# A change to a kernel

A Trainium2 kernel in raw Bass. Each change is traced through the code before it is run; then its result is given, and at the end why.

## The inputs

From the reference program:

~~~python
D_MODEL = 1024
BATCH = 1
SEQ = 1024
DEPTH = 2
DEC_BATCH = 8
DEC_SEQ = 8
PAST_LEN = 1024
PAGE_SIZE = 128
HEAD_DIM = 64
N_EVEN = (DEPTH + 1) // 2
N_ODD = DEPTH // 2
NSA_HEADS = 8
NSA_KV = 2
NSA_REP = NSA_HEADS // NSA_KV
CMP_STRIDE = 16
CMP_BLOCK = 2 * CMP_STRIDE
CMP_HIDDEN = 2 * HEAD_DIM
SEL_BLOCK = 64
N_SELECT = 16
WINDOW = 512
Q_BLOCK = 128
ROPE_DIM = HEAD_DIM // 4
ROPE_THETA = 500000.0
RWKV_HEADS = 8
RWKV_WIDTH = RWKV_HEADS * HEAD_DIM
LORA_W = 64
LORA_A = 64
LORA_G = 128
RWKV_GN_EPS = 64e-5
GLA_HEADS = 4
GLA_DK = D_MODEL // 2 // GLA_HEADS
GLA_DV = D_MODEL // GLA_HEADS
GLA_RANK = 16
GLA_TAU = 16.0
GLA_CHUNK = 64
D_FF = ((8 * D_MODEL // 3 + 255) // 256) * 256
NSA_Q = NSA_HEADS * HEAD_DIM
NSA_KVW = 3 * 2 * NSA_KV * HEAD_DIM
NSA_IN = NSA_Q + NSA_KVW + 3 * NSA_HEADS
RWKV_IN = 3 * RWKV_WIDTH + LORA_W + LORA_A + LORA_G
EVEN_IN = NSA_IN + RWKV_IN
MIX_WIDTH = NSA_Q + RWKV_WIDTH
GLA_KW = GLA_HEADS * GLA_DK
GLA_VW = GLA_HEADS * GLA_DV
~~~

The reference program's inputs, by name, type and shape:

~~~text
x_prompt: float32 [1, 1024, 1024]
x_sample: float32 [8, 8, 1024]
cache_nsa_kv: float32 [1, 80, 128, 4, 2, 64]
cache_nsa_win: float32 [1, 8, 512, 2, 2, 64]
state_rwkv: float32 [1, 8, 8, 64, 64]
state_rwkv_shift: float32 [1, 8, 1792]
state_gla: float32 [1, 8, 4, 128, 256]
page_table: int32 [8, 8]
norm_mix: float32 [2, 1024]
norm_ffn: float32 [2, 1024]
w_in_even: float32 [1, 1024, 3096]
nsa_qnorm: float32 [1, 64]
nsa_knorm: float32 [1, 3, 64]
cmp_w1: float32 [1, 2, 32, 64, 128]
cmp_w2: float32 [1, 2, 128, 64]
cmp_pe: float32 [1, 2, 32, 64]
rwkv_mu: float32 [1, 1792]
rwkv_w0: float32 [1, 512]
rwkv_wB: float32 [1, 64, 512]
rwkv_a0: float32 [1, 512]
rwkv_aB: float32 [1, 64, 512]
rwkv_gB: float32 [1, 128, 512]
rwkv_kk: float32 [1, 512]
rwkv_ka: float32 [1, 512]
rwkv_rk: float32 [1, 8, 64]
rwkv_ln_w: float32 [1, 512]
rwkv_ln_b: float32 [1, 512]
w_out_even: float32 [1, 1024, 1024]
w_in_odd: float32 [1, 1024, 3088]
gla_gate_up: float32 [1, 16, 512]
gla_gate_b: float32 [1, 512]
gla_norm: float32 [1, 256]
w_out_odd: float32 [1, 1024, 1024]
ffn_gate: float32 [2, 1024, 2816]
ffn_up: float32 [2, 1024, 2816]
ffn_down: float32 [2, 2816, 1024]
~~~

## The kernel

This version passes the check below. Parts that the changes do not touch are left out, as marked.

~~~python
from contextlib import ExitStack
import numpy as np
import concourse.bass as bass
from concourse import mybir
F32 = mybir.dt.float32
F32R = mybir.dt.float32r
I32 = mybir.dt.int32
BF16 = mybir.dt.bfloat16
ALU = mybir.AluOpType
ACT = mybir.ActivationFunctionType
AX = mybir.AxisListType.X
ds = bass.ds
# ... lines 13 to 38 left out
        "ones": np.ones((P, P)),
        "upto": (c64 >= t64) * 1.0,
        "upto8": (c64 >= t64) * same8 * 1.0,
        "bcol": np.broadcast_to((np.arange(8)[:, None] == c64[0][None, :] // 8) * 1.0, (P, 8, 64)),
        "brow": (t64 // 8 == np.arange(8)[None, :]) * 1.0,
        "scan": np.broadcast_to(np.where(np.arange(TOK) < NP, np.arange(TOK) % 64, np.arange(TOK) % 8)[None, :] != 0, (P, TOK)) * 1.0,
        "blk": (i[:, None] // 64 == i[None, :] // 64) * 1.0,
        "causal": np.where(i[None, :] <= i[:, None], 0.0, NEG),
        "window": np.where(i[None, :] > i[:, None], 0.0, NEG),
        "cmpmask": np.where(16 * np.arange(NCMP)[None, None, :] + 31 <= (i[:, None] + 128 * np.arange(8)[None, :])[:, :, None], 0.0, NEG),
        "seen": (i[:, None] >= 31) * 1.0,
        "id2": (t64 == c64) * 1.0,
        "below": (c64 < t64) * 1.0,
        "above": (c64 > t64) * 1.0,
        "below8": (c64 < t64) * same8 * 1.0,
        "above8": (c64 > t64) * same8 * 1.0,
        "smask": np.where(np.arange(8)[None, :] <= i[:, None] % 8, 0.0, NEG),
        "swmask": np.where(np.arange(8)[None, :] > i[:, None] % 8, 0.0, NEG),
        "selmap": ((16 * i[:, None] <= 64 * np.arange(NSEL)[None, :] + 63) & (16 * i[:, None] + 31 >= 64 * np.arange(NSEL)[None, :]) & (i[:, None] < NCMP)) * 1.0,
        "samerow": ((i[:, None] // 32 == i[None, :] // 32) & (i[:, None] % 8 == i[None, :] % 8)) * 1.0,
        "blkid": np.broadcast_to(np.arange(NSEL)[None, :] * 1.0, (P, NSEL)),
    }
    half = 8
    inv = (np.float32(500000.0) ** (-np.arange(half, dtype=np.float32) / np.float32(half))).astype(np.float32)
    pos = np.concatenate([np.arange(NP), 1024 + np.arange(NS) % SS, np.zeros(64)]).astype(np.float32)
    ang = pos[:, None] * inv[None, :]
    rope = np.concatenate([np.cos(ang), np.sin(ang)], axis=1).reshape(9, P, 16).transpose(1, 0, 2)
    parts["rope"] = rope
    return {k: np.ascontiguousarray(v, dtype=np.float32) for k, v in parts.items()}
GLA_CONST = ("ident", "ones", "upto", "upto8", "bcol", "brow", "scan")
PARAMS = (("mix", 16), ("ffn", 16), ("mu", 14), ("w0", 4), ("a0", 4), ("kk", 4), ("ka", 4), ("rk", 4),
          ("lnw", 4), ("lnb", 4), ("gb", 4), ("gn", 2), ("eps", 1), ("gneps", 1))
def names(**items):
    return type("Names", (), items)()
def spare_products(pe, out, left, right, n):
    for _ in range(n):
        pe.matmul(out, left, right, start=True, stop=True)
class Counted:
    def __init__(self, sem):
        self.sem = sem
        self.waited = {}
    def mark(self, instruction):
        instruction.then_inc(self.sem, 1)
    def next(self, engine, n=1):
        who = str(engine.engine)
        self.waited[who] = self.waited.get(who, 0) + n
        engine.wait_ge(self.sem, self.waited[who])
class Signal(Counted):
    def __init__(self, nc, ctx, name):
        Counted.__init__(self, ctx.enter_context(nc.semaphore(name)))
def signals(nc, ctx, prefix, listed):
    return names(**{n: Signal(nc, ctx, prefix + n) for n in listed.split()})
def allocate(nc, ctx):
    sb = lambda name, shape: ctx.enter_context(nc.sbuf_tensor(name, shape, F32))
    sem = lambda n: ctx.enter_context(nc.semaphore(n))
    param = sb("param", [P, sum(n for _, n in PARAMS)])
    col, at = {}, 0
    for name, n in PARAMS:
        col[name] = param[:, at:at + n]
        at += n
    with ExitStack() as whole:
        resid = whole.enter_context(nc.sbuf_tensor("resid", [P, KT, TOK], F32))
    low = ctx.enter_context(nc.sbuf_tensor("resid_low", [P, KT, TOK], F32R))
    g = names(nc=nc, param=param, col=col, resid=resid, resid_low=low, mean=sb("mean", [P, P]))
    g.next_sum = g.next_square = None
    g.norm_signals = signals(nc, ctx, "norm_", "squares mean_ready root_ready next_squared next_summed normed")
    g.const_here = sem("const_here")
    g.window_copied, g.resid_stored = sem("window_copied"), sem("resid_stored")
    g.acts_here = [sem(f"acts_here{i}") for i in range(KT)]
    g.x_here, g.param_here = [sem(f"x_here{c}") for c in range(3)], sem("param_here")
    g.out_sems = names(**{n: sem("wo_" + n) for n in ("here0", "here1")})
    g.ps = ctx.enter_context(nc.psum_tensor("ps", [P, 8, 512], F32))
    return g
def allocate_mixer(g, ctx, shapes):
    sb = lambda name, shape: ctx.enter_context(g.nc.sbuf_tensor(name, shape, F32))
    layer = g.layer
    const = sb(f"const{layer}", [P, sum(int(np.prod(s[1:])) for s in shapes.values())])
    items, at = {}, 0
    for name, s in shapes.items():
        n = int(np.prod(s[1:]))
        v = const[:, at:at + n]
        items[name] = v.rearrange("p (a b) -> p a b", b=s[2]) if len(s) == 3 else v
        at += n
    with ExitStack() as whole:
        act = whole.enter_context(g.nc.sbuf_tensor(f"act{layer}", [P, KT, TOK], F32))
    act_high = None
    if layer == 0:
        ctx.enter_context(g.nc.sbuf_tensor("act_place", [P, KT, TOK], F32))
    else:
        act_high = ctx.enter_context(g.nc.sbuf_tensor("act_high", [P, KT, TOK], F32R))
    m = names(nc=g.nc, next_sum=g.next_sum, next_square=g.next_square, const=const, resid_low=g.resid_low, resid_stored=g.resid_stored, spilled=g.spilled, out_here=(g.out_sems.here0, g.out_sems.here1), col=g.col, resid=g.resid, mean=g.mean, ps=g.ps, norm_signals=g.norm_signals,
              const_here=g.const_here, acts_here=g.acts_here, x_here=g.x_here, param_here=g.param_here, layer=layer, act=act, act_high=act_high, shapes=shapes, **items)
    return m
def load_inputs(g, d):
    nc = g.nc
    with nc.Block() as block:
        @block.sync
        def _(sp):
            for c, (o, n) in enumerate(CH):
                sp.dma_start(g.resid[:, :, o:o + n], d.x[:, :, o:o + n]).then_inc(g.x_here[c], 16)
                if c == 0:
                    sp.dma_start(g.param[:, :], d.param).then_inc(g.param_here, 16)
        @block.gpsimd
        def _(pool):
            pool.memset(g.mean[:, :], 1.0 / D)
HALF = TOK // 2
CHUNK = HALF // 2
OUT_ORDER = (0, 4, 1, 5, 2, 6, 3, 7)
PAIRS = FT // 2
SUBS = ((0, 4), (4, 4), (8, 3))
ZONES = ((0, 1, 2, 3), (0, 1, 2, 3), (0, 2, 3))
UNITS = 2 * PAIRS + 4 * len(SUBS)
DOWN_ORDER = ((1, 3, 2, 0), (0, 1, 2, 3), (0, 1, 2, 3))
PARKED = (0, 4, 1, 5, 6, 7)
A_BANK, B_BANK, D_BANK, C_BANK = 0, 2, 4, 6
MEAN_BANKS = (2, 3, 4)
FF_SEMS = "early high both " \
          "hi lo done out squared sq_added rest_ready sums_ready summed sum_high sum_low prod " \
          "out_a1 out_b out_d out_a2 out_c1 out_a3 out_c2 scaled silu_done hid_done hid_turned hid_stored turn_stored"
FF_ROWS = dict(set_high=7, set_low=7, set_here=7, raw_here=2, quarter_high=2, quarter_low=2, parked=2, back=4, resid_here=4)
def feed_forward_signals(nc, ctx):
    sem = lambda n: ctx.enter_context(nc.semaphore("ff_" + n))
    one = {n: sem(n) for n in FF_SEMS.split()}
    return names(**one, **{n: [sem(f"{n}{i}") for i in range(m)] for n, m in FF_ROWS.items()})
def clear_signals(pool, ids):
    for i in ids:
        if i - 1 not in ids:
            pool.sem_clear(range(i, next(z for z in range(i, 257) if z not in ids)))
def output_and_feed_forward(g, layer, act_in, waiting, held, w_out, gain, w_gate, w_up, w_down, hid, const_size, resid_from, resid_to, win_to, win_from):
    nc = g.nc
    name = f"ff{layer}_"
    so, norm, ps = g.out_sems, g.norm_signals, g.ps
    with ExitStack() as ctx:
        def at(n, offset, shape, dt=F32):
            with ExitStack() as own:
                if offset:
                    own.enter_context(nc.sbuf_tensor(f"{name}{n}_before", [P, offset], F32))
                return own.enter_context(nc.sbuf_tensor(name + n, shape, dt))
        if layer == 0:
            o = const_size + KT * TOK
            g.next_sum, g.next_square = at("next_sum", o, [P, TOK]), at("next_square", o + TOK, [P, TOK])
            other_square = at("other_square", o - TOK, [P, TOK])
            assert o - TOK >= 14 * HALF and o + 2 * TOK <= 28 * HALF
        zone = 14 * HALF
        sets = [at(f"sets{i}", 2 * zone * i, [P, 2, 2, 7, HALF], F32R) for i in range(2)]
        sets_raw = [at(f"sets_raw{i}", 2 * zone * i, [P, 2, 2, 7, HALF], F32) for i in range(2)]
        places = [2 * zone + TOK * i for i in range(2 * KT)]
        for_high, for_low = places[0:4] + places[7:11], places[11:16] + places[4:7]
        ah = [at(f"mix_high{k}", for_high[k], [P, TOK], F32R) for k in range(KT)]
        al = [at(f"mix_low{k}", for_low[k], [P, TOK], F32R) for k in range(KT)]
        sums = at("sums", 4 * zone, [P, 4, 4, P])
        o = 2 * zone + 2 * KT * TOK
        raw = at("raw", o, [P, 2, KT, P])
        o += 2 * KT * P
        qh = [at(f"quarter_high{f}", o + 2 * KT * P * f, [P, KT // (f + 1), P], F32R) for f in range(2)]
        ql = [at(f"quarter_low{f}", o + (KT * P, 5 * KT * P // 2)[f], [P, KT // (f + 1), P], F32R) for f in range(2)]
        o += 3 * KT * P
        sh, sl = at("sum_high", o, [P, 4, 4, P], F32R), at("sum_low", o + 16 * P, [P, 4, 4, P], F32R)
        wh = [at(f"wh{i}", o + 2 * KT * P * i, [P, KT, P], F32R) for i in range(2)]
        wl, w = ([at(f"{n}{i}", o + 2 * KT * P * i + KT * P, [P, KT, P], dt) for i in range(2)] for n, dt in (("wl", F32R), ("w", F32)))
        o += 4 * KT * P
        sqsum, sq_rest = at("sqsum", o, [P, TOK]), at("sq_rest", o + TOK, [P, NS])
        early_rest, early_diff = at("early_rest", o + TOK + NS, [P, HALF]), at("early_diff", o + TOK + NS + HALF, [P, HALF])
        last_square = sums[:, :, :, :].rearrange("p a k m -> p (a k m)")[:, 0:TOK]
        rs = sqsum
        gates, ups, turned = g.resid[:, 0:2, :], g.resid[:, 4:6, :], g.resid[:, 6:8, :]
        turned, last_turned = (x.rearrange("p a (b n) -> p (a b) n", b=2) for x in (turned, gates))
        turned_of = lambda i: last_turned if i == PAIRS - 1 else turned
        part = lambda x, a, z, v, s: x[a // 2][:, a % 2:a % 2 + z - a, v, s, :]
        set_raw = lambda j, s: sets_raw[j // 2][:, j % 2, 1, s, :]
        set_of = lambda j, v, s: sets[j // 2][:, j % 2, v, s, :]
        quarter = lambda x, i: x[:, i // 2, HALF * (i % 2):HALF * (i % 2) + HALF]
        half = lambda t, i: g.resid[:, t, HALF * i:HALF * i + HALF]
        first_sums = [quarter(gates, i)[:, 0:4 * P].rearrange("p (k m) -> p k m", k=4) for i in (0, 2, 1, 3)]
        sum_of = lambda n, i: (sums[:, i, 0:len(zones(n)), :] if n else first_sums[i])
        in_banks = lambda x: x.rearrange("p (c n) -> p c n", c=2)
        from_bank = lambda bank: ps[:, bank:bank + 2, 0:CHUNK]
        fs = g.ff_sems
        early, high, both = (Counted(x) for x in (fs.early, fs.high, fs.both))
        hi, lo, done, out = fs.hi, fs.lo, fs.done, fs.out
        squared, sq_added, rest_ready, sums_ready = fs.squared, fs.sq_added, fs.rest_ready, fs.sums_ready
        set_high, set_low, set_here = fs.set_high, fs.set_low, fs.set_here
        raw_here, quarter_high, quarter_low = fs.raw_here, fs.quarter_high, fs.quarter_low
        summed, sum_high, sum_low, prod = fs.summed, fs.sum_high, fs.sum_low, fs.prod
        out_a1, out_b, out_d, out_a2 = fs.out_a1, fs.out_b, fs.out_d, fs.out_a2
        out_c1, out_a3, out_c2 = fs.out_c1, fs.out_a3, fs.out_c2
        scaled, silu_done = fs.scaled, fs.silu_done
        hid_done, hid_turned, hid_stored, turn_stored = fs.hid_done, fs.hid_turned, fs.hid_stored, fs.turn_stored
        parked, back, resid_here = fs.parked, fs.back, fs.resid_here
        loaded = lambda i: held[i] if layer == 1 and i < 2 else w[i % 2]
        here = (so.here0, so.here1)
        first_ready, third_ready = (1, 3, 5, 7), (2, 4, 6, 8)
        def kind(n):
            return ("gate", "up")[n % 2] if n < 2 * PAIRS else "down"
        def sub(n):
            return (n - 2 * PAIRS) // 4
        def zones(n):
            return range(4) if kind(n) != "down" else ZONES[sub(n)]
        def down_pair(n):
            return DOWN_ORDER[sub(n)][(n - 2 * PAIRS) % 4]
        def opens(n):
            return 2 * PAIRS <= n < UNITS and (n - 2 * PAIRS) % 4 == 0
        def half_of(n, x, i):
            k = len(zones(n))
            return x[:, i:2 * k:2, :] if kind(n) == "down" else x[:, k * i:k * i + k, :]
        def block_sum(j, s):
            if j == 2:
                return early_rest[:, :] if s == 6 else quarter(ups, s - 2)
            return early_diff[:, :] if (j, s) == (3, 4) else set_raw(j, s)
        def direct(n, f):
            x = raw[:, f, 0:2 * len(zones(n)), :]
            return x if f == 0 else half_of(n, raw[:, f, :, :], 1)
# ... lines 251 to 256 stand in the diff
                sp.dma_start(w[i % 2][:, :, :], w_out[OUT_ORDER[i]]).then_inc(here[i % 2], 16)
            def load_resid(q):
                for t in OUT_ORDER[2 * q:2 * q + 2]:
                    sp.dma_start(g.resid[:, t, :], resid_from[:, t, :]).then_inc(resid_here[q], 16)
            def park(i):
                t = OUT_ORDER[i]
# ... lines 263 to 279 stand in the diff
                sp.dma_start(hid[i, 6], ups[:, 1, HALF:TOK]).then_inc(hid_stored, 16)
            def store_turned(i):
                sp.wait_ge(hid_turned, i + 1)
                sp.dma_start(hid[i, 2:6].rearrange("s p n -> p s n"), turned_of(i)).then_inc(turn_stored, 16)
            def load_set(p, s):
                first, k = SUBS[p]
                sp.wait_ge(prod, 7 * (2 * PAIRS + 4 * p - 1) + s + 1)
                if s == 0:
                    sp.wait_ge(hid_stored, 32 * (first + k))
                    sp.wait_ge(turn_stored, 16 * (first + k))
                for x, (a, z) in enumerate(zone_parts(p)):
                    i = first + (a if p < 2 else x)
                    sp.dma_start(part(sets_raw, a, z, 1, s), hid[i:i + z - a, s].rearrange("j p n -> p j n")).then_inc(set_here[s], 16)
            def bring_back(q):
                t = 2 * DOWN_ORDER[0][q]
                sp.dma_start(g.resid[:, t:t + 2, :], g.parked[:, t:t + 2, :]).then_inc(back[q], 16)
            if layer == 0:
                load_out(0)
                for k in range(4, KT):
                    sp.dma_start(act_in[:, k, :], waiting[:, k - 4, :]).then_inc(g.acts_here[k], 16)
                    if k == 5:
# ... lines 301 to 307 stand in the diff
                sp.wait_ge(done, i - 1)
                load_out(i)
                park(i - 2)
# ... lines 311 to 318 stand in the diff
                if 2 <= n < 2 * PAIRS and kind(n - 1) == "up" or n == 2 * PAIRS + 1:
                    store_hidden(n // 2 - 1)
                if n >= 2 and kind(n) == "gate":
                    store_turned(n // 2 - 1)
                if n == 2 * PAIRS + 2:
                    sp.wait_ge(hid_turned, PAIRS)
                    sp.wait_ge(hid_stored, 32 * PAIRS)
                    bring_back(2)
                    store_turned(PAIRS - 1)
                if n == 2 * PAIRS + 3:
                    sp.wait_ge(turn_stored, 16 * PAIRS)
                    bring_back(3)
                if opens(n + 1):
                    for s in range(7):
                        load_set(sub(n + 1), s)
                if layer == 0 and 1 <= n <= NB:
                    sp.dma_start(win_to[n - 1], win_from[n - 1, 8:512, :]).then_inc(g.window_copied, 16)
            for n in range(UNITS - 4, UNITS):
                for f, ready in ((1, out_a3), (0, out_c2)):
                    t = 2 * down_pair(n) + f
                    sp.wait_ge(ready, n + 1)
                    sp.dma_start(resid_to[:, t, :], g.resid[:, t, :]).then_inc(g.resid_stored, 16)
        @block.gpsimd
        def _(pool):
            def low_out(i):
                pool.wait_ge(hi, i + 1)
                k = 2 if i == 0 else 0
                if k:
                    early.mark(pool.tensor_tensor(wl[0][:, 0:k, :], loaded(0)[:, 0:k, :], wh[0][:, 0:k, :].bitcast(F32), ALU.subtract))
# ... lines 348 to 355 stand in the diff
                for x, (u, v) in enumerate(((wh, ah), (wl, ah), (wh, al))):
                    for c, (o, m) in enumerate(CH):
                        mm = pe.matmul(ps[:, 3 * (i % 2) + c, 0:m], u[i % 2][:, k, :], v[k][:, o:o + m],
                                       start=(k == 0 and x == 0), stop=(k == KT - 1 and x == 2))
                return mm
            def product(n, q, bank, left_high, left_low, first=True, of=None):
                of = range(len(zones(n))) if of is None else of
                if opens(n):
                    pe.wait_ge(set_low[q], 4 + sub(n) + 1)
                for j in of:
                    z = zones(n)[j]
                    if n == 0:
                        pe.wait_ge(set_low[q], j + 1)
                    for x, (u, v) in enumerate(((left_high, 0), (left_low, 0), (left_high, 1))):
                        for c in range(2):
                            mm = pe.matmul(ps[:, bank + c, 0:CHUNK], u[:, j, :], set_of(z, v, q)[:, CHUNK * c:CHUNK * c + CHUNK],
                                           start=(first and j == 0 and x == 0), stop=(j == len(zones(n)) - 1 and x == 2), skip_group_check=True)
                if j == len(zones(n)) - 1:
                    mm.then_inc(prod, 1)
            def squares_summed():
                pe.wait_ge(sq_added, KT - 1)
                pe.wait_ge(out_b, 1)
                pe.wait_ge(out_d, 1)
                for bank, (o, m) in zip(MEAN_BANKS, CH):
                    pe.matmul(ps[:, bank, 0:m], g.mean[:, :], sqsum[:, o:o + m], start=True, stop=True).then_inc(norm.mean_ready.sem, 1)
            spare_products(pe, ps[:, 7, 0:256], g.mean[:, :], act_in[:, 7 * layer, 0:256], 5)
            for i in range(KT):
                if i == 0:
                    early.next(pe)
                else:
                    pe.wait_ge(lo, i + 1)
                if i >= 2:
                    pe.wait_ge(out, i - 1)
                for k in range(KT):
                    if i == 0:
                        both.next(pe)
                        if k == 2:
                            pe.wait_ge(lo, 1)
                    mm = output_products(i, k)
                mm.then_inc(done, 1)
            for n in range(UNITS):
                k = len(zones(n))
                a11, a12 = ((half_of(n, qh[0], i), half_of(n, ql[0], i)) for i in range(2))
                a22 = (qh[1], ql[1])
                pe.wait_ge(quarter_low[0], n + 1)
                if n == 0:
                    pe.wait_ge(out, KT - 1)
                    product(n, 0, A_BANK, *a11, of=(0, 1))
                    pe.wait_ge(out, KT)
                    product(n, 1, B_BANK, *a12, of=(0, 1))
                    pe.wait_ge(quarter_low[1], 1)
                    product(n, 2, D_BANK, *a22, of=(0, 1))
                    product(n, 0, A_BANK, *a11, of=(2, 3))
                    product(n, 1, B_BANK, *a12, of=(2, 3))
                    product(n, 2, D_BANK, *a22, of=(2, 3))
                else:
                    pe.wait_ge(out_a3, n)
                    product(n, 0, A_BANK, *a11)
                    pe.wait_ge(out_b, n)
                    if n == 1:
                        pe.wait_ge(norm.root_ready.sem, 3 * g.norms + 3)
                    product(n, 1, B_BANK, *a12)
                    pe.wait_ge(quarter_low[1], n + 1)
                    pe.wait_ge(out_d, n)
# ... lines 420 to 438 left out
        def _(act):
            def high_out(i):
                act.wait_ge(here[i % 2], 16 * (layer * KT // 2 + i // 2 + 1))
# ... lines 442 to 459 left out
            def opening(j, s):
                if s < 2:
                    t = j + 4 * s
                    act.activation(set_of(j, 0, s), half(t, 0), ACT.Copy, scale=gain[:, t:t + 1]).then_inc(set_high[s], 1)
# ... lines 464 to 467 left out
                act.activation(set_of(j, 0, s), block_sum(j, s), ACT.Copy, scale=scale).then_inc(set_high[s], 1)
            def next_set(p, s):
                act.wait_ge(set_here[s], 32 * (p + 1))
                for a, z in zone_parts(p):
                    act.activation(part(sets, a, z, 0, s), part(sets_raw, a, z, 1, s), ACT.Copy).then_inc(set_high[s], 1)
            def high_quarters(n, f):
                act.wait_ge(raw_here[f], 16 * (n + 1))
# ... lines 475 to 477 left out
                act.activation(qh[f][:, 0:x.shape[1], :], x, ACT.Copy).then_inc(quarter_high[f], 1)
            def high_sum(n, i):
                act.wait_ge(summed, n + 1)
# ... lines 481 to 483 left out
            def moved(n, q, bank, i, signal):
                if kind(n) != "down":
# ... lines 486 to 488 left out
                    to = quarter(gates if kind(n) == "gate" else ups, i)
# ... lines 490 to 503 left out
            def freed(n):
                if n == 0:
                    act.wait_ge(parked[0], 64)
                elif kind(n) == "gate":
# ... lines 508 to 511 left out
            begun = 3 if layer == 0 else 2
            for k in range(begun):
                if layer == 1:
# ... lines 515 to 517 left out
            for k in range(begun, KT):
                if layer == 0 and k >= 4:
                    act.wait_ge(g.acts_here[k], 16)
                if layer == 1 and k < 6:
# ... lines 522 to 578 left out
            for n in range(1, UNITS):
                high_sum(n, 3)
                if opens(n):
                    next_set(sub(n), 4)
# ... lines 583 to 587 left out
                if layer == 0 and n > UNITS - 4:
                    next_square(2 * (n - UNITS + 3), out_c2, n - 1)
                if opens(n):
                    next_set(sub(n), 5)
                if n + 1 < UNITS:
                    high_quarters(n + 1, 0)
                moved(n, 2, D_BANK, 2, out_d)
                if opens(n):
                    next_set(sub(n), 6)
                if n + 1 < UNITS:
                    high_quarters(n + 1, 1)
                if layer == 0 and n > UNITS - 4:
                    next_square(2 * (n - UNITS + 3) + 1, out_c2, n - 1)
                if opens(n + 1):
                    next_set(sub(n + 1), 0)
                moved(n, 3, A_BANK, 1, out_a2)
                if n + 1 < UNITS:
                    high_sum(n + 1, 0)
                if opens(n + 1):
                    next_set(sub(n + 1), 1)
                moved(n, 4, C_BANK, 3, out_c1)
                if n + 1 < UNITS:
                    high_sum(n + 1, 1)
                    if opens(n + 1):
                        next_set(sub(n + 1), 2)
                    high_sum(n + 1, 2)
                    if opens(n + 1):
                        next_set(sub(n + 1), 3)
            if layer == 0:
                next_square(7, out_a3, UNITS - 1)
                next_square(6, out_c2, UNITS - 1)
        @block.vector
        def _(dve):
            def subtract(to, x, y):
                return dve.tensor_tensor(to, x, y, ALU.subtract)
            def fold(i):
                dve.wait_ge(resid_here[i // 2], 32)
# ... lines 625 to 651 left out
            def opening(j, s):
                dve.wait_ge(set_high[s], j + 1)
# ... lines 654 to 660 left out
                m.then_inc(set_low[s], 1)
            def next_set(p, s):
                for x, (a, z) in enumerate(zone_parts(p)):
                    dve.wait_ge(set_high[s], 4 + 2 * p + x + 1)
                    m = subtract(part(sets, a, z, 1, s), part(sets_raw, a, z, 1, s), part(sets, a, z, 0, s).bitcast(F32))
                m.then_inc(set_low[s], 1)
            def quarter_sums(n):
                for f in range(2):
                    dve.wait_ge(raw_here[f], 16 * (n + 1))
                a11, a12, a21, a22 = (half_of(n, raw[:, f, :, :], i) for f in range(2) for i in range(2))
# ... lines 671 to 677 left out
                dve.tensor_tensor(to[3], a12, to[0], ALU.add).then_inc(summed, 1)
            def low_quarters(n, f):
                x = direct(n, f)
                k = x.shape[1]
                dve.wait_ge(quarter_high[f], n + 1)
                subtract(ql[f][:, 0:k, :], x, qh[f][:, 0:k, :].bitcast(F32)).then_inc(quarter_low[f], 1)
# ... lines 684 to 687 left out
            def block_of(n, i):
                if kind(n) == "down":
                    return half(2 * down_pair(n) + i // 2, i % 2)
                return quarter(gates if kind(n) == "gate" else ups, i)
# ... lines 692 to 695 left out
            def finish(n):
# ... lines 697 to 699 left out
                if kind(n) == "down" or n == 2 * PAIRS - 1:
# ... lines 701 to 706 left out
            def scale(n):
                dve.drain()
                for f in range(2):
                    if kind(n) == "gate":
# ... lines 711 to 713 left out
            def first_added(n):
                if sub(n) == 0 and n > 2 * PAIRS:
                    dve.wait_ge(back[n - 2 * PAIRS], 16)
                dve.drain()
                added(n, 0, A_BANK, 0).then_inc(out_a1, 1)
            def turn(i):
                turned = turned_of(i)
                if i == 0:
                    dve.wait_ge(parked[1], 32)
# ... lines 723 to 734 left out
            for k in range(KT):
                high.next(dve)
                if layer == 1 and k == 5:
                    dve.wait_ge(lo, 2)
                both.mark(subtract(al[k][:, :], act_in[:, k, :], ah[k][:, :].bitcast(F32)))
            for i in range(KT):
# ... lines 741 to 752 left out
                if i == 5:
                    dve.wait_ge(parked[0], 64)
# ... lines 755 to 798 left out
            for n in range(1, UNITS):
                down = kind(n) == "down"
                low_sum(n, 3)
                finish(n - 1)
                if opens(n):
                    next_set(sub(n), 3)
                if down:
                    first_added(n)
                if opens(n):
                    next_set(sub(n), 4)
                elif n + 1 < UNITS and n != 2 * PAIRS + 1:
# ... lines 810 to 813 left out
                if layer == 0 and n > UNITS - 4:
                    norm.next_squared.next(dve)
                    if n > UNITS - 3:
# ... lines 817 to 821 left out
                if kind(n) == "gate" and n >= 2:
# ... lines 823 to 826 left out
                elif n + 1 < UNITS and not opens(n):
                    low_quarters(n + 1, 0)
                if down:
                    added(n, 2, D_BANK, 2).then_inc(out_d, 1)
                if opens(n):
                    next_set(sub(n), 5)
                elif n + 1 < UNITS and not late:
                    low_quarters(n + 1, 1)
                if down:
# ... lines 836 to 840 left out
                if n + 1 < UNITS and not opens(n):
                    low_sum(n + 1, 0)
                if opens(n + 1):
                    next_set(sub(n + 1), 0)
                if down:
                    added(n, 4, C_BANK, 3).then_inc(out_c1, 1)
                if opens(n):
                    next_set(sub(n), 6)
                    low_quarters(n + 1, 0)
                    low_quarters(n + 1, 1)
                elif n + 1 < UNITS:
                    low_sum(n + 1, 1)
                if opens(n + 1):
                    next_set(sub(n + 1), 1)
                if layer == 0 and n > UNITS - 4:
# ... lines 856 to 868 left out
                if n + 1 < UNITS:
                    low_sum(n + 1, 2)
                    if opens(n + 1):
                        next_set(sub(n + 1), 2)
            finish(UNITS - 1)
            if layer == 0:
                norm.next_squared.next(dve)
                sum_next(other_square)
def nsa_project(g, d, rw, c):
# ... lines 878 to 884 left out
    with ExitStack() as ctx:
        sem = lambda s: ctx.enter_context(nc.semaphore("np_" + s))
# ... lines 887 to 895 left out
        rw_mean, rw_centered, rw_var, rw_root, rw_gate, rw_gated = (sem("rw_" + n) for n in ("mean", "centered", "var", "root", "gate", "gated"))
        product, squared, summed, root, scaled = sem("product"), sem("squared"), sem("summed"), sem("root"), sem("scaled")
# ... lines 898 to 973 left out
        def _(act):
# ... lines 975 to 982 left out
            for t, R in tiles:
                b = 3 * (t % 2)
                act.wait_ge(product, t + 1)
                if t >= 1:
                    act.wait_ge(summed, t)
# ... lines 988 to 991 left out
                act.wait_ge(summed, t + 1)
# ... lines 993 to 1002 left out
        def _(dve):
# ... lines 1004 to 1025 left out
            for t, R in tiles:
# ... lines 1027 to 1032 left out
                dve.tensor_reduce(rn[0:R, 1, :], sq[0:R, :].rearrange("p (h c) -> p h c", c=HD), AX, ALU.add).then_inc(summed, 1)
# ... lines 1034 to 1060 left out
    sem = lambda s: ctx.enter_context(nc.semaphore("nc_" + s))
# ... lines 1062 to 1071 left out
def compress_pages(d, c, eng, s, of, here):
    for b in (2 * of, 2 * of + 1):
        for i in range(8):
            at = (4 * (s % 2) + b) * 8 + i
            page = eng.value_load(c.pt[0:1, at:at + 1], min_val=0, max_val=79)
            eng.dma_start(c.past[s % 2][:, 2 * b:2 * b + 2, i * 64:(i + 1) * 64],
# ... lines 1078 to 1082 left out
        sem = lambda s: ctx.enter_context(nc.semaphore("nc_" + s))
# ... lines 1084 to 1221 left out
def sample_buffers(g, ctx):
# ... lines 1223 to 1230 left out
    g.gate = sb("gate", [P, 4, 3])
# ... lines 1232 to 1246 left out
def nsa_prompt(g, d):
# ... lines 1248 to 1261 left out
        at = 448 if y < short else 768
# ... lines 1263 to 1269 left out
    with ExitStack() as ctx:
        sem = lambda s: ctx.enter_context(nc.semaphore("na_" + s))
# ... lines 1272 to 1282 left out
        masks_ready, blank, summed, stored = sem("masks_ready"), sem("blank"), sem("summed"), sem("stored")
# ... lines 1284 to 1287 left out
        def _(sp):
# ... lines 1289 to 1295 left out
            for i in range(4):
                for b2 in range(2):
                    for h in range(8):
                        r0 = 64 * b2 + 8 * h
                        sp.dma_start(g.gate[r0:r0 + 8, i, :], d.gate_rows[(2 * i + b2) * 8:(2 * i + b2) * 8 + 8, 3 * h:3 * h + 3])\
# ... lines 1301 to 1309 left out
        def _(pe):
# ... lines 1311 to 1356 left out
            def values(y):
# ... lines 1358 to 1370 left out
                mm.then_inc(summed, 1)
# ... lines 1372 to 1392 left out
        def _(act):
# ... lines 1394 to 1406 left out
            def move(x):
# ... lines 1408 to 1410 left out
                if y >= 2:
                    act.wait_ge(summed, y - 1)
# ... lines 1413 to 1440 left out
        def _(dve):
# ... lines 1442 to 1452 left out
            def weights(y, gr):
# ... lines 1454 to 1456 left out
                gate = lambda c: g.gates[:, t, 3 * (4 * gr + r) + c:3 * (4 * gr + r) + c + 1]
# ... lines 1458 to 1461 left out
                m = dve.tensor_scalar(x[:, 0:n], x[:, 0:n], weight[:, i % 4, 0:1], gate(1 + part), ALU.mult, ALU.mult)
                if part == 1:
                    c = x[:, 640:640 + NCMP]
                    m = dve.tensor_scalar(c, c, weight[:, i % 4, 1:2], gate(0), ALU.mult, ALU.mult)
                m.then_inc(scaled, 1)
            def store(t):
                dve.wait_ge(summed, 8 * t + 8)
# ... lines 1469 to 1495 left out
def nsa_sample(g, d):
    nc = g.nc
    with ExitStack() as ctx:
        sem = lambda s: ctx.enter_context(nc.semaphore("ns_" + s))
# ... lines 1500 to 1502 left out
        newv, gate = g.newv, g.gate
# ... lines 1504 to 1522 left out
        turned, moved, summed, mixed, o_turned, o_out = (sem(s) for s in ("turned", "moved", "summed", "mixed", "o_turned", "o_out"))
        block = ctx.enter_context(nc.Block())
        @block.sync
        def _(sp):
            load_past(g, d, sp, 4)
            sp.wait_ge(summed, 1)
            load_past(g, d, sp, 6)
        @block.gpsimd
        def _(pool):
            pool.wait_ge(queries, 1)
            load_past(g, d, pool, 5)
            pool.wait_ge(summed, 1)
            load_past(g, d, pool, 7)
        @block.tensor
        def _(pe):
# ... lines 1538 to 1594 left out
            def values_rest(i):
# ... lines 1596 to 1602 left out
                mm.then_inc(summed, 1)
# ... lines 1604 to 1656 left out
        def _(dve):
# ... lines 1658 to 1709 left out
            def sums(i):
# ... lines 1711 to 1717 left out
                dve.tensor_tensor(weight[:, 0:2], weight[:, 0:2], gate[:, i, 1:3], ALU.mult)
            def mix(i):
                dve.wait_ge(summed, i + 1)
# ... lines 1721 to 1725 left out
                dve.scalar_tensor_tensor(o[:, :], g.ps[:, 6, 0:64], gate[:, i, 0:1], o[:, :], ALU.mult, ALU.add).then_inc(mixed, 1)
# ... lines 1727 to 1746 left out
def rwkv_mix(g, d, late):
    nc = g.nc
    with ExitStack() as ctx:
# ... lines 1750 to 1753 left out
        with ExitStack() as first:
            sq = first.enter_context(nc.sbuf_tensor("rw_norm_sq", [P, 2, KT, 384], F32))
            rs = first.enter_context(nc.sbuf_tensor("rw_norm_rs", [P, 3, 384], F32))
# ... lines 1757 to 1759 left out
        b = names(
# ... lines 1761 to 1768 left out
            raw=[sb("raw", [P, TOK])[:, :], idle[:, 2, :]],
# ... lines 1770 to 1781 left out
        h = signals(nc, ctx, "rh_", "scored masked tokens powers wg_ready wg_out u_ready u_out y_ready y_out s_ready s_out m8_s "
                    "lowered mixed squared rooted logged summed decayed factored spared bonus_in centered scaled shifted")
        w_here = [ctx.enter_context(nc.semaphore("rw_w_here0")), ctx.enter_context(nc.semaphore("rw_w_here1"))]
        small, st_here, stored, y_stored = (ctx.enter_context(nc.semaphore("rw_" + n)) for n in ("small", "st_here", "stored", "y_stored"))
# ... lines 1786 to 1801 left out
def rwkv_features(g, d, b, s, w_here, small, st_here, sq, rs):
# ... lines 1803 to 1810 left out
    with nc.Block() as block:
# ... lines 1812 to 1872 left out
        def _(act):
            def raw(x, half):
# ... lines 1875 to 1877 left out
                for p, o, n in ps3(half):
                    a = act.activation(b.raw[x % 2][:, o:o + n], p, ACT.Copy)
# ... lines 1880 to 1892 left out
            raw(LORA, 0)
            act.wait_ge(s.mixed_in.sem, LORA + 1)
            s.lora_ready.mark(act.activation(b.lora[0:64, 0, :], b.lora[0:64, 0, :], ACT.Tanh))
            raw(KEYS, 1)
            raw(RECEPTANCE, 0)
# ... lines 1898 to 1909 left out
            raw(GATE, 0)
# ... lines 1911 to 1916 left out
            raw(VALUES, 1)
        @block.vector
        def _(dve):
            ar = lambda which: b.ar[0][:, :, which, :]
            chunked = lambda x: x.rearrange("p (c t) -> p c t", t=64)
            def mixed(x):
                i = RWKV_FIRST[x]
                out = b.lora[:, i, :] if i < 2 else (b.r[:, :], b.k[:, :], b.v[0])[i - 2]
                y = b.raw[x % 2]
# ... lines 1926 to 1984 left out
def rwkv_heads(g, d, b, s, w_here, st_here, stored, y_stored, filled, taken):
# ... lines 1986 to 1992 left out
    def fills(j):
# ... lines 1994 to 1996 left out
        gate = [] if j == 0 else [(f"gate{c}", 0) for c in range(3)]
        if j == 3:
            return early + later + gate
        tail = [] if j == 2 else [("nz0", 0), ("nz1", 1), ("nz2", 0), ("na0", 1), ("na1", 0), ("na2", 1)]
        return ([("k0", 0)] + early + [("k1", 0), ("k2", 1), ("r0", 0)] + later + [("r1", 1)] + [(f"kk{c}", 0) for c in range(3)]
                + [("r2", 1), ("v0", 0), ("v1", 1)] + gate + [("v2", 1)] + tail + [("bonus0", 0), ("bonus1", 1), ("bonus2", 0)])
    place, count = {}, [0, 0]
# ... lines 2004 to 2008 left out
    mixed, squared, rooted, logged, summed, decayed = s.mixed, s.squared, s.rooted, s.logged, s.summed, s.decayed
    factored, spared, bonus_in, centered, scaled, shifted = s.factored, s.spared, s.bonus_in, s.centered, s.scaled, s.shifted
    def full(eng, j, name):
        x, n = place[j, name]
        eng.wait_ge(filled[x], n + 1)
    def free(eng, j, name):
        x, n = place[j, name]
        if n:
            eng.wait_ge(taken[x], n)
    def consumed(eng, j, name):
        x, n = place[j, name]
        eng.wait_ge(taken[x], n + 1)
# ... lines 2021 to 2030 left out
    with nc.Block() as block:
        @block.sync
        def _(sp):
            for j in range(4):
# ... lines 2035 to 2039 left out
                if j >= 1:
                    for c in range(3):
                        consumed(sp, j, f"gate{c}")
# ... lines 2043 to 2061 left out
        def _(pe):
# ... lines 2063 to 2202 left out
            def gate(j, c):
                single(j, f"gate{c}", b.lw[:, 1, P * (j - 1):P * j], b.lora[:, 1, :])
# ... lines 2205 to 2221 left out
            def beside(j, x):
                if j == 3:
# ... lines 2224 to 2227 left out
                    elif 24 <= x <= 26:
                        gate(j, x - 24)
# ... lines 2230 to 2296 left out
                if 24 <= x <= 26 and j >= 1:
                    gate(j, x - 24)
# ... lines 2299 to 2348 left out
        def _(act):
# ... lines 2350 to 2364 left out
            def raw(j, what, c):
# ... lines 2366 to 2371 left out
                took(j, name, act.activation(b.raw[n % 2][:, o:o + m], g.ps[:, bank(j, name), 0:m], ACT.Copy))
# ... lines 2373 to 2382 left out
            def decay(j, x):
                if x == 0:
                    summed.next(act)
# ... lines 2386 to 2392 left out
            def beside(j, x):
# ... lines 2394 to 2416 left out
                if x in (3, 7, 9):
                    raw(j, "k", (3, 7, 9).index(x))
# ... lines 2419 to 2424 left out
                if x in (13, 16, 20):
                    raw(j, "r", (13, 16, 20).index(x))
# ... lines 2427 to 2430 left out
                if x in (22, 25, 29):
                    raw(j, "v", (22, 25, 29).index(x))
# ... lines 2433 to 2476 left out
        def _(dve):
# ... lines 2478 to 2538 left out
            def mix(j, what, step):
                n = 3 * j + "krv".index(what)
                tile = RWKV_USES[5 + n]
                x, out = b.raw[n % 2], (b.k[:, :], b.r[:, :], b.v[(j + 1) % 2])["krv".index(what)]
# ... lines 2543 to 2555 left out
            def beside(j, x):
# ... lines 2557 to 2559 left out
                if j >= 1:
# ... lines 2561 to 2582 left out
                    if 25 <= x <= 27:
                        dve.drain()
                        t, ps = from_bank(j, f"gate{x - 25}")
                        took(j, f"gate{x - 25}", dve.tensor_tensor(y[:, t], y[:, t], ps, ALU.mult))
                if j == 3:
                    return
                if j == 0:
# ... lines 2590 to 2592 left out
                    if x == 8:
                        dve.drain()
                        summed.mark(dve.tensor_tensor(b.lw_[:, :], b.cum[:, :], b.lw_[:, :], ALU.subtract))
# ... lines 2596 to 2638 left out
                if j < 2:
# ... lines 2640 to 2642 left out
                    if x == 35:
                        dve.drain()
                        summed.mark(dve.tensor_tensor(b.lw_[:, :], b.cum[:, :], b.lw_[:, :], ALU.subtract))
# ... lines 2646 to 2676 left out
def gla_mix(g, d, const_size):
    nc = g.nc
    with ExitStack() as ctx:
        sb = lambda s, shape, dt=F32: ctx.enter_context(nc.sbuf_tensor("gl_" + s, shape, dt))
        two = lambda s, shape: [sb(f"{s}{i}", shape) for i in range(2)]
        sem = lambda s: ctx.enter_context(nc.semaphore("gl_" + s))
        here_size = sum(int(np.prod(g.shapes[n][1:])) for n in g.shapes)
        with ExitStack() as first:
            first.enter_context(nc.sbuf_tensor("gl_norm_before", [P, const_size - here_size + 2 * TOK + 16], F32))
            rs = first.enter_context(nc.sbuf_tensor("gl_norm_rs", [P, 3, 384], F32))
        square, root, ref, dec = sb("square", [P, 9]), sb("root", [P, 9]), sb("ref", [P, 2, 24]), two("dec", [P, 24])
        junk, up = sb("junk", [P, 256]), sb("up", [P, 512])
        raw0, at, kt = sb("raw0", [P, 9, 256]), sb("at", [P, 9, 64]), sb("kt", [P, 9, P])
        shared = sb("shared", [P, TOK])
        states = sb("shifted", [P, 3, TOK])
        b = names(
# ... lines 2693 to 2698 left out
            v=sb("v", [P, 9, 256]), raw=[raw0, sb("raw1", [P, 9, 256])],
            junk=junk, square=square, root=root, ref=ref, dec=dec, at=at, kt=kt,
            st=sb("st", [P, 4, 256]), st8=sb("st8", [P, NB, 256]), gate=sb("gate", [P, 2, TOK]))
# ... lines 2702 to 2707 left out
def gla_heads(g, d, b, s, signal, here, first_here, small, st_here, st_stored, st8_stored, o_stored, rs):
# ... lines 2709 to 2713 left out
    first = "G0 K0 Q0 G1 L0 K1 G2 L1 L2 K2 Q1 Q2 V0 V1 V2 V3 V4 V5 V6 V7 V8 F0 F1 F2 F3 F4 F5 F6 F7 F8"
# ... lines 2715 to 2718 left out
    def sequence(h):
        listed = (first if h < 0 else middle if h < 3 else fourth if h == 3 else last).split()
# ... lines 2721 to 2733 left out
    def full(eng, h, x):
        eng.wait_ge(s.filled, place[h, x][0] + 1)
    def consumed(eng, h, x):
        eng.wait_ge(s.taken_d if by_vector(x) else s.taken_a, place[h, x][1])
    def free(eng, h, x):
        n = place[h, x][0]
        if n >= 4:
            consumed(eng, *order[n - 4])
    def outer_bank(h, t):
        return 2 if h == 3 and t == 9 else 0
    def gate_of(h, y):
        return (b.q, b.k)[y][:, :] if h == 3 else b.gate[:, y, :]
# ... lines 2746 to 2758 left out
        name, to = units[u], b.stage[u % 2]
# ... lines 2760 to 2768 left out
    def used(eng, u):
        name = units[u]
        n = int(name[1]) if len(name) > 1 else 4
        if name == "G":
            full(eng, -1, "G2")
        elif name[0] in "KQ":
            full(eng, n - 1, name[0] + "2")
        elif name[0] in "AB":
            full(eng, n - 1, "V8")
        else:
            full(eng, n - 1, "R2" if name[0] == "R" else "R5")
# ... lines 2780 to 2786 left out
    with nc.Block() as block:
        @block.sync
        def _(sp):
# ... lines 2790 to 2795 left out
            for h in phases:
                q = h - 1
                if 0 <= q < 3:
                    consumed(sp, h, "N4")
                    sp.dma_start(d.gla_out[:, 2 * q:2 * q + 2, :], b.gate[:, :, :]).then_inc(o_stored, 16)
# ... lines 2801 to 2852 left out
        def _(pe):
# ... lines 2854 to 2932 left out
            for h in phases:
                n, q = h + 1, h - 1
                for x in sequence(h):
# ... lines 2936 to 2940 left out
                    if kind == "N":
                        raw = b.raw[q % 2]
                        pe.wait_ge(scaled.sem, 3 * q + (3 if t == 4 else 1 + t % 2))
                        free(pe, h, x)
                        if t < 4:
                            for r in range(4):
                                mm = pe.transpose(out[:, r * P:r * P + P], raw[:, 4 * (t % 2) + r, P * (t // 2):P * (t // 2) + P], g.ident)
                        else:
                            for y in range(2):
                                mm = pe.transpose(out[:, NS * y:NS * y + NS], raw[0:NS, 8, P * y:P * y + P], g.ident[0:NS, 0:NS])
# ... lines 2951 to 2979 left out
        def _(act):
            def took(a):
                a.then_inc(s.taken_a, 1)
            def out(h, t):
# ... lines 2984 to 2988 left out
                o_out.mark(act.activation(b.raw[h % 2][0:R, t, :], ps, ACT.Copy))
# ... lines 2990 to 3074 left out
        def _(dve):
# ... lines 3076 to 3100 left out
            def scale(q):
                raw = b.raw[q % 2]
# ... lines 3103 to 3106 left out
                for y in range(2):
                    part = raw[:, 4 * y:4 * y + 4, :]
                    scaled.mark(dve.tensor_tensor(part, part, b.root[:, 4 * y:4 * y + 4].unsqueeze(2).to_broadcast([P, 4, 256]), ALU.mult))
                scaled.mark(dve.tensor_scalar(raw[0:NS, 8, :], raw[0:NS, 8, :], b.root[0:NS, 8:9], None, ALU.mult))
            def gated(h, t):
# ... lines 3112 to 3116 left out
                to = b.gate if q < 3 else g.act[:, 6:8, :]
# ... lines 3118 to 3202 left out
def program(nc, d, shapes):
    const_size = sum(int(np.prod(v[1:])) for v in shapes.values())
    with ExitStack() as ctx:
        g = allocate(nc, ctx)
        g.spilled = nc.dram_tensor("spilled_tokens", (P, KT, TOK), F32, kind="Internal").ap()
        g.parked = nc.dram_tensor("parked_tokens", (P, KT, TOK), F32, kind="Internal").ap()
        hid = nc.dram_tensor("hidden_sets", (PAIRS, 7, P, HALF), F32, kind="Internal").ap()
        load_inputs(g, d)
        for layer in range(2):
            g.layer = layer
            with ExitStack() as mixer:
                m = allocate_mixer(g, mixer, shapes if layer == 0 else {n: shapes[n] for n in GLA_CONST})
                m.norms = 2 * layer
                held = None
                if layer == 0:
# ... lines 3218 to 3230 left out
            if layer == 0:
# ... lines 3232 to 3234 left out
            g.norms = 2 * layer + 1
            output_and_feed_forward(g, layer, m.act, d.rwkv_out, held, (d.w_out_even, d.w_out_odd)[layer],
                                    g.col["ffn"][:, KT * layer:KT * layer + KT], d.wg[layer], d.wu[layer], d.wd[layer], hid, const_size, (d.x, g.spilled)[layer], (g.spilled, d.y)[layer], d.win_rows, d.cache_win_rows)
# ... lines 3238 to 3321 left out
~~~

## The check

Each version is built for the chip and then run in the instruction-level simulator with its race detector on. The run must end, and the outputs must be finite and agree with the reference within bounds. A version can fail by a data race, a semaphore race, a deadlock, NaN or inf, wrong values, a read of memory that it has not written, or a refusal by the build. The simulator fills memory that was never written with NaN and refuses most reads of bytes that still belong to an earlier tile.

## Change 1, to the kernel above

~~~diff
--- before.py
+++ after.py
@@ -251,6 +251,17 @@
         def zone_parts(p):
             return ((0, 2), (2, 4)) if p < 2 else ((0, 1), (2, 4))
         block = ctx.enter_context(nc.Block())
+        def load(eng, n):
+            if n >= 1:
+                eng.wait_ge(summed, n)
+            for f in range(2):
+                if n >= 1:
+                    eng.wait_ge(quarter_low[f], n)
+                if kind(n) == "down":
+                    first, k = SUBS[sub(n)]
+                    eng.dma_start(raw[:, f, 0:2 * k, :], w_down[2 * down_pair(n) + f, :, 2 * first:2 * first + 2 * k, :]).then_inc(raw_here[f], 16)
+                else:
+                    eng.dma_start(raw[:, f, :, :], (w_gate if kind(n) == "gate" else w_up)[2 * (n // 2) + f]).then_inc(raw_here[f], 16)
         @block.sync
         def _(sp):
             def load_out(i):
@@ -263,17 +274,6 @@
                 if t in PARKED:
                     sp.wait_ge(out, i + 1)
                     sp.dma_start(g.parked[:, t, :], g.resid[:, t, :]).then_inc(parked[t >= 6], 16)
-            def load(n):
-                if n >= 1:
-                    sp.wait_ge(summed, n)
-                for f in range(2):
-                    if n >= 1:
-                        sp.wait_ge(quarter_low[f], n)
-                    if kind(n) == "down":
-                        first, k = SUBS[sub(n)]
-                        sp.dma_start(raw[:, f, 0:2 * k, :], w_down[2 * down_pair(n) + f, :, 2 * first:2 * first + 2 * k, :]).then_inc(raw_here[f], 16)
-                    else:
-                        sp.dma_start(raw[:, f, :, :], (w_gate if kind(n) == "gate" else w_up)[2 * (n // 2) + f]).then_inc(raw_here[f], 16)
             def store_hidden(i):
                 sp.wait_ge(hid_done, 2 * i + 2)
                 sp.dma_start(hid[i, 0:2].rearrange("s p n -> p s n"), ups[:, :, 0:HALF]).then_inc(hid_stored, 16)
@@ -301,7 +301,6 @@
                         load_out(1)
             load_resid(0)
             load_resid(1)
-            load(0)
             load_resid(2)
             load_resid(3)
             for i in range(2, KT):
@@ -311,8 +310,6 @@
             park(KT - 2)
             park(KT - 1)
             for n in range(UNITS):
-                if n + 1 < UNITS:
-                    load(n + 1)
                 if n == 2 * PAIRS:
                     sp.wait_ge(turn_stored, 16 * (PAIRS - 1))
                     bring_back(1)
@@ -348,8 +345,11 @@
                 pool.tensor_tensor(wl[i % 2][:, k:KT, :], loaded(i)[:, k:KT, :], wh[i % 2][:, k:KT, :].bitcast(F32), ALU.subtract).then_inc(lo, 1)
             if layer == 0:
                 clear_signals(pool, sorted(nc.free_semaphores))
+            load(pool, 0)
             for i in range(KT):
                 low_out(i)
+            for n in range(1, UNITS):
+                load(pool, n)
         @block.tensor
         def _(pe):
             def output_products(i, k):
~~~

### Trace

1. The diff, hunk by hunk.
 - Hunk 1 adds `load(eng, n)` at block level. It waits `summed` and `quarter_low[f]`, writes `raw[:, f]`, and increments `raw_here[f]` by 16.
 - Hunk 2 removes the same function from the sync engine, where the waits were `sp.wait_ge`.
 - Hunk 3 removes `load(0)` between `load_resid(1)` and `load_resid(2)`.
 - Hunk 4 removes `load(n + 1)` from the head of sync's unit loop.
 - Hunk 5 puts `load(pool, 0)` after `clear_signals` and before the `low_out` loop, and `load(pool, n)` for n = 1..UNITS-1 after it.

2. Names and legality. `summed`, `quarter_low`, `raw_here`, `raw`, `kind`, `sub` and `down_pair` are all bound before `block` is made. Source and destination keep their shapes: `[P, KT, P]` for gate and up, `[P, 2k, P]` for down, with k = 4, 4, 3. `raw` is F32 SBUF and is also the destination in the old code, so no cast is involved. The Trainium skill allows plain DMAs from GpSimd, and transpose is what it reserves for the hardware queues. The same kernel issues DMAs from `pool` in `load_past(g, d, pool, 5)`. In each load a row of `raw[:, f]` is one run of 8*128*4 = 4096 contiguous bytes per partition on the SBUF side, or 6*128*4 = 3072 with k = 3, so many short runs, which could exhaust the descriptor carveout, are not in sight there.

3. First load. Does `load(pool, 0)` lose an ordering that sync gave it? On sync, the lines before the old call are `load_out(0)`, the `act_in` loads, `load_out(1)`, `load_resid(0)` and `load_resid(1)`. The body of `load_out` is one DMA, and `load_resid` has no wait either. So the old `load(0)` depended on nothing but the block's start. With TOK = 1088, HALF = 544 and `zone` = 7616, `raw` begins at 2*7616 + 16*1088 = 32640 floats and ends at 34688. `ah` and `al` end at 32640, and `quarter_high` begins at 34688. Of the buffers in this function, none that pool or sync writes at this time lies there. Where `held` lies is in left-out lines, but its readers were equally unordered with the old call.

4. The clear beside it. In layer 0 pool first runs `clear_signals(pool, sorted(nc.free_semaphores))`. Could it clear `raw_here`? `fs.raw_here` is taken through `nc.semaphore` and is held while the block runs, so it is not among the free ones. The load also comes after the clear in pool's own program.

5. Reuse of `raw`, n = 1. Pool waits `summed >= 1` and, per f, `quarter_low[f] >= 1`.
 - Readers of load 0 on the vector engine are `quarter_sums(0)`, whose last instruction increments `summed`, and `low_quarters(0, f)`, which increments `quarter_low[f]`.
 - The scalar reader is `high_quarters(0, f)`, which increments `quarter_high[f]`; `low_quarters` waits `quarter_high[f] >= 1`.
 So both engines' reads are behind the two waits. A middle trip, n = 10, has the same chain with 10. The last, n = UNITS-1, waits UNITS-1, and its consumers wait 16*UNITS.

6. `raw_here[f]` as a counter. A full completion is 16, and an intermediate value says nothing about data. Can load n+1 contribute to a wait meant for load n? Load n+1 on index f is issued only after `summed >= n+1`. That follows `dve.wait_ge(raw_here[f], 16 * (n + 1))` for both f, and after `quarter_low[f]`, which follows the scalar engine's wait of the same value. One DMA per semaphore is in flight, and all increments come from pool's DMAs. The thresholds remain exact.

7. Pool as a blocked queue. Could `load(1)`, standing behind eight `low_out` calls, make a cycle? `low_out(i)` waits `hi >= i + 1`, from the output-projection phase. In the old order `load(1)` stood in sync behind `park(KT - 1)`, and tile `OUT_ORDER[7]` = 7 is in `PARKED`, so it waited `out >= 8`. `out` of the eighth product follows the tensor engine's `pe.wait_ge(lo, 8)`, hence pool's last `low_out`. The old `load(1)` was thus issued after the eighth `low_out` as well, so nothing that this phase needs can depend on load 1. After that, pool waits only for `summed` and `quarter_low`, which need load n-1, already issued. No cycle appears on printed lines.

8. `load(pool, 0)` does not hold pool: n = 0 has no waits, and a DMA start returns to the queue. `low_out(0)` follows.

9. Waits that left sync are `summed` and `quarter_low`. Did a later sync DMA rest on them?
 - `store_hidden(i)` has its own `hid_done >= 2i+2`, and `store_turned(i)` has `hid_turned >= i+1`.
 - `load_set(p, s)` waits `prod`. For p = 0, s = 0 it waits 7*(2*PAIRS - 1) + 1, plus `hid_stored` 32*4 and `turn_stored` 16*4. The tensor engine's reads of that set are finished by then, and the elementwise reads stand before them through `set_high` and `set_low`.
 - `bring_back(1)` overwrites tiles 6 and 7 at n = 2*PAIRS. Their last reader is the turned store, covered by `turn_stored >= 16 * (PAIRS - 1)`. The parked copy being read was waited for by `dve.wait_ge(parked[1], 32)` in `turn(0)`, which precedes those stores.
 - `bring_back(2)` writes tiles 4 and 5, which is `ups`, behind `hid_turned >= PAIRS` and `hid_stored >= 32 * PAIRS`.
 - `bring_back(3)` writes tiles 0 and 1, which is `gates`, behind `turn_stored >= 16 * PAIRS`.
 Each carries a wait of its own.

10. Final stores. For unit UNITS-4 the old sync had already passed load UNITS-1, so it knew more than now. Is `ready >= n + 1` enough alone? For unit UNITS-1 no load wait ever followed that unit's sums, so its store had only `out_a3` and `out_c2`. The scalar engine's `next_square(7, out_a3, ...)` and `next_square(6, out_c2, ...)` read the same tiles on the same signals. The writes in `finish` are partly left out, but the form is identical for the four units.

11. The window copies at n = 1..8 may be issued sooner, n = 1 right after the parks. They move cache rows to output rows in DRAM and touch no SBUF; no printed line of this block accesses those rows otherwise.

12. Speed. Pool descriptor writing can be held back by the vector engine's two-port modes, per the Trainium skill. That delays a load, and every consumer waits on `raw_here`, so values do not change.

13. Weighing. No printed line gives a race, a cycle or an unwritten read. The riskiest new access is pool's write of `raw[:, f]` for unit n over the operands of unit n-1. It is closed by `eng.wait_ge(summed, n)` with `eng.wait_ge(quarter_low[f], n)`. The remaining doubt is a hidden reliance in the left-out `finish`, `freed` or `turn` lines. The forecast is a pass.

Verdict before the run: it passes the check (chance of passing: 87 in 100).

### Result

The version failed with a semaphore race.

~~~text
SemaphoreRace: Pool (I-40756) drains, which waits for semaphore $215 ff_raw_here0 to reach 1088, the software DGE's count for the DMAs it queued on it, but the semaphore is at 544 after being decremented or cleared without a dma_reset: on hardware Pool is still waiting (dma_reset the semaphore before clearing it).
~~~

## Trying a fix

The message concerns Pool's software-DGE bookkeeping, not `raw`. FT is 2816/128 = 22, so `PAIRS` is 11 and `UNITS` 34. Each layer puts 34 DMAs of 16 on `raw_here[0]`: 544. Pool's count over both layers is 1088, while the semaphore shows 544, layer 1's share. The thresholds `16 * (n + 1)` restart in layer 1, so the semaphore is cleared between the layers; that call is in left-out lines, likely through `clear_signals`, whose `pool.sem_clear` has no reset. Sync's hardware-queue loads kept no such count; `load(pool, 0)` and `load(pool, n)` created it. Step 4 looked only at layer 0's clear. The repair is to reset the count with the value. Doing it in `clear_signals` also covers `raw_here[1]` and other Pool DMA semaphores cleared there.

~~~diff
--- before.py
+++ after.py
@@ -164,5 +164,7 @@
     for i in ids:
         if i - 1 not in ids:
-            pool.sem_clear(range(i, next(z for z in range(i, 257) if z not in ids)))
+            cleared = range(i, next(z for z in range(i, 257) if z not in ids))
+            pool.dma_reset(cleared)
+            pool.sem_clear(cleared)
 def output_and_feed_forward(g, layer, act_in, waiting, held, w_out, gain, w_gate, w_up, w_down, hid, const_size, resid_from, resid_to, win_to, win_from):
     nc = g.nc
~~~

Pool's count on `ff_raw_here0` should restart at zero with the semaphore, so the drain after layer 1 expects 544 and finds 544. No space, threshold or load order changes. The risks are that `dma_reset` takes another argument form than `sem_clear`, that the left-out clear does not pass through `clear_signals`, or that the reset meets a DMA not yet known to be complete. The message's own advice outweighs these, and a pass is likelier than not. Chance of passing: 70 in 100.

The patched version passed the check.

The pass confirms that resetting Pool's count with the semaphore cures the fault; the patched version was not run on a chip. All of change 1 is kept, and no wait is added. That the clear between the layers goes through `clear_signals` was a guess at left-out lines, which the pass bears out. "FT is 2816/128 = 22" also rests on a left-out line, though 544 = 34 * 16 agrees. Cover for other semaphores was not tested alone.

## Why change 1 failed

The deciding rule comes from the message: the software DGE keeps a running count for each semaphore that Pool's DMAs increment, a drain of Pool can wait for that count, as the one after layer 1's loads did here, and a clear without `dma_reset` leaves it standing. Before the change, sync started the same DMAs on its hardware queue, so Pool had no count on `raw_here` to fall out of step.

The message says that on hardware Pool would still be waiting; that was not run.

The trace in hindsight. Step 6 stopped short. Its "The thresholds remain exact." holds for the waits within a layer, which the message does not fault, but the step followed `raw_here` through the units of one layer and never into the second call. Step 4 asked only whether the printed clear could hit a held semaphore, not how a semaphore used in layer 0 starts again at zero in layer 1.

The printed code shows the need. `16 * (n + 1)` has no layer term, while `here[i % 2]` is awaited at `16 * (layer * KT // 2 + i // 2 + 1)` and a norm signal at `3 * g.norms + 3`. The two styles separate semaphores that restart from those that count on.

Step 2 accepted Pool as issuer from the precedent `load_past(g, d, pool, 5)` and the transpose rule, without comparing how the semaphore lives on each queue. Step 13 then placed the remaining doubt in left-out lines of `finish`, `freed` or `turn`, and its forecast of a pass was wrong. The patched version changes only `clear_signals`, away from all three.

Step 7's "After that, pool waits only for `summed` and `quarter_low`" names the waits in `pool`'s printed code and leaves out the drain's wait, which the message reports. The reuse of `raw` in step 5 and the absence of a cycle among the waits that step 7 names are deciding points that hold.

To carry over. When a DMA moves from sync to the Pool queue, check whether its semaphore is ever decremented or cleared, as thresholds that restart in each layer suggest. By the message, the software DGE's count survives a clear made without a dma_reset, and the reset belongs before the clear.
